# A change to a kernel

A Trainium2 kernel in Tile. Each change is traced through the code before it is run; then its result is given, and at the end why.

## The inputs

From the reference program:

~~~python
D_MODEL = 1024
BATCH = 1
SEQ = 512
DEPTH = 2
CTX_LEN = 256
GRID_W = 64
HEAD_DIM = 64
FOURIER_W = 256
FOURIER_GROUPS = 4
ATTN_HEADS = 6
ATTN_KV_HEADS = 2
ATTN_GROUP = ATTN_HEADS // ATTN_KV_HEADS
ATTN_W = ATTN_HEADS * HEAD_DIM
KV_W = ATTN_KV_HEADS * HEAD_DIM
RWKV_HEADS = 6
RWKV_W = RWKV_HEADS * HEAD_DIM
MIX_W = FOURIER_W + ATTN_W + RWKV_W
WINDOW = 128
BLOCK = 128
ROPE_BASE = 10000.0
DECAY_LORA = 64
ICLR_LORA = 64
GATE_LORA = 128
CONV_W = 3
FFN_DIM = 2752
N_MOD = 9
NORM_EPS = 1e-6
GN_EPS = 64e-5
IN_WIDTHS = (FOURIER_W, ATTN_W, KV_W, KV_W, RWKV_W, RWKV_W, RWKV_W, DECAY_LORA, DECAY_LORA, ICLR_LORA, ICLR_LORA, GATE_LORA)
IN_W = FOURIER_W + ATTN_W + 2 * KV_W + 3 * RWKV_W + 2 * DECAY_LORA + 2 * ICLR_LORA + GATE_LORA
kernel_name = 'hybrid_fourier_swa_rwkv7_prefix_dit'
_drawn_inputs = setup_inputs
def setup_inputs(seed: int = 0) -> dict:
    key = jax.random.key(seed)
    ks = jax.random.split(key, 32)
    L, D, F = DEPTH, D_MODEL, FFN_DIM
    f32 = jnp.float32
    def nrm(i, shape, scale):
        return jax.random.normal(ks[i], shape, f32) * scale
    return {
        'x': nrm(0, (BATCH, SEQ, D), 1.0),
        'c': nrm(1, (BATCH, D), 1.0),
        'ctx': nrm(2, (BATCH, CTX_LEN, D), 1.0),
        'c_ctx': nrm(3, (D,), 1.0),
        'mod_w': nrm(4, (L, D, N_MOD * D), 0.5 * D ** -0.5),
        'mod_b': nrm(5, (L, N_MOD * D), 0.02),
        'norm_g': 1.0 + nrm(6, (L, 6, D), 0.05),
        'ffn1_wi': nrm(7, (L, D, 2 * F), D ** -0.5),
        'ffn1_wo': nrm(8, (L, F, D), F ** -0.5),
        'mix_w_in': nrm(9, (L, D, IN_W), D ** -0.5),
        'mix_w_out': nrm(10, (L, MIX_W, D), MIX_W ** -0.5),
        'attn_sink': nrm(11, (L, ATTN_HEADS), 0.5),
        'rwkv_conv': nrm(12, (L, CONV_W, 3 * RWKV_W), 0.2).at[:, CONV_W // 2].add(1.0),
        'rwkv_w0': jax.random.uniform(ks[13], (L, 2, RWKV_W), f32, -6.0, 1.0),
        'rwkv_w2': nrm(14, (L, 2, DECAY_LORA, RWKV_W), 0.1),
        'rwkv_a0': nrm(15, (L, 2, RWKV_W), 0.5),
        'rwkv_a2': nrm(16, (L, 2, ICLR_LORA, RWKV_W), 0.5 * ICLR_LORA ** -0.5),
        'rwkv_g2': nrm(17, (L, GATE_LORA, RWKV_W), GATE_LORA ** -0.5),
        'rwkv_k_k': 0.85 + nrm(18, (L, RWKV_W), 0.05),
        'rwkv_k_a': 1.0 + nrm(19, (L, RWKV_W), 0.05),
        'rwkv_r_k': nrm(20, (L, RWKV_HEADS, HEAD_DIM), 0.1),
        'rwkv_ln_g': 1.0 + nrm(21, (L, RWKV_W), 0.05),
        'rwkv_ln_b': nrm(22, (L, RWKV_W), 0.02),
        'ffn2_wi': nrm(23, (L, D, 2 * F), D ** -0.5),
        'ffn2_wo': nrm(24, (L, F, D), F ** -0.5),
    }
def setup_inputs(seed=0):
    import zlib
    import numpy as np
    out = dict(_drawn_inputs(seed))
    spreads = {}
    factors = {'attn_sink': 64.0,
     'rwkv_w2': 4.426,
     'rwkv_k_k': 15.117,
     'rwkv_k_a': 3.852,
     'rwkv_ln_g': 13.609,
     'rwkv_ln_b': 33.991}
    for name, (base, spread) in spreads.items():
        noise = np.random.default_rng([zlib.crc32(name.encode()), seed]).standard_normal(out[name].shape)
        drawn = base * np.exp(spread * noise) if base else spread * noise
        out[name] = jnp.asarray(drawn.astype(out[name].dtype))
    for name, factor in factors.items():
        out[name] = (out[name] * factor).astype(out[name].dtype)
    return out
~~~

## The kernel

This version passes the check below. Parts that the changes do not touch are left out, as marked.

~~~python
from contextlib import ExitStack
import numpy as np
import concourse.bass as bass
import concourse.tile as tile
from concourse import mybir
F32 = mybir.dt.float32
F32R = mybir.dt.float32r
BF = mybir.dt.bfloat16
AF = mybir.ActivationFunctionType
OP = mybir.AluOpType
AX = mybir.AxisListType
PS = bass.MemoryType.PSUM
DR = bass.MemoryType.DRAM
D, S, CL, DEPTH, FFN = 1024, 512, 256, 2, 2752
NT = S + CL
FT = [(i, min(128, FFN - i)) for i in range(0, FFN, 128)]
LAT = [("l", i) for i in range(4)]
CTX = [("c", i) for i in range(2)]
def r32(ap):
    return ap.bitcast(F32)
TOTAL = {True: 250.0, False: 215.0}
class Net:
    def __init__(self, ctx, tc, a, out):
        self.ctx, self.tc, self.nc, self.a, self.out = ctx, tc, tc.nc, a, out
        nc = self.nc
        P = lambda n, **k: ctx.enter_context(self.pool(n, **k))
# ... lines 27 to 29 left out
        self.dp = P("dram", bufs=1, space=DR)
        self.dma = nc.sync.dma_start
        cp = self.cp
        self.ident = self.const("ident", [128, 128])
        self.eps = cp.tile([128, 1], F32, name="eps")
# ... lines 35 to 40 left out
        self.hT = None
        self.late = []
    marks = None
    def mark(self, label):
        if self.marks is not None:
            self.marks.append((label, self.nc.next_id()))
    def pool(self, name, bufs=1, **k):
        if k.get("space") != DR:
            k["reuse_waits"] = "tile"
        return self.tc.tile_pool(name=name, bufs=bufs, **k)
    def const(self, name, shape, key=None):
        t = self.cp.tile(shape, F32, name=name)
        self.dma(t, self.a[key or name])
        return t
    def layer_params(self, l):
        nc, a = self.nc, self.a
        st = self.xp.tile([128, 128], F32, name="prow", tag="prow", bufs=2)
# ... lines 58 to 64 left out
        ps = self.pst.tile([128, 512], F32, name="pm", tag="m")
        nc.tensor.transpose(ps[:, :128], st, self.ident)
        pc = self.cp.tile([128, 96], F32, name=f"pcol", bufs=2)
        nc.vector.tensor_copy(pc, ps[:, :96])
        return pc
    def cond(self):
        nc = self.nc
        rows = self.xp.tile([16, 128], F32, name="crow", tag="prow", bufs=2)
        self.dma(rows[0:8], self.a["c"][0].rearrange("(k p) -> k p", p=128))
        self.dma(rows[8:16], self.a["c_ctx"].rearrange("(k p) -> k p", p=128))
        sl = self.xp.tile([16, 128], F32, name="crow2", tag="prow", bufs=2)
        nc.scalar.activation(sl, rows, AF.Silu)
        ps = self.pst.tile([128, 512], F32, name="pm", tag="m")
        nc.tensor.transpose(ps[:, :16], sl, self.ident[:16, :16])
        cT = self.cp.tile([128, 16], F32, name="cT")
        nc.vector.tensor_copy(cT, ps[:, :16])
        self.cT = cT
        self.cTz = self.cp.tile([128, 8, 32], F32, name="cTz")
# ... lines 83 to 87 left out
    def behind(self, inst):
        if self.anchor is not None:
            self.tc.add_manual_dep(inst.ins, self.anchor.ins.name, mybir.DependencyInfo(
                mybir.DependencyClass.NoSync, mybir.DependencyReason.DATA), reason="spread over the recurrence")
    def mod_tiles(self, l):
        if l not in self.md:
            self.md[l] = [self.dp.tile([2, D], F32, name=f"md{l}_{m}") for m in range(9)]
            self.mcol[l] = self.cp.tile([128, 2, 9, 8], F32, name="mcol", bufs=2)
    def mod_steps(self, l, m, wp, pf):
# ... lines 97 to 99 left out
        for h in range(2):
            cs = slice(m * D + h * 512, m * D + (h + 1) * 512)
            st = {}
            def part(q, cs=cs, st=st):
                self.mark('mod')
                w = wp.tile([128, 4, 512], F32, name="wmod", bufs=2)
                self.dma(w, self.a["mod_w"][l, q * 512:(q + 1) * 512, cs].rearrange("(k p) c -> p k c", p=128))
                if q == 0:
                    st["ps"] = pf([128, 512])
                for g in range(4):
                    r = slice(32 * g, 32 * g + 32)
                    self.behind(nc.tensor.matmul(st["ps"][r], lhsT=self.cTz[:, 4 * q + g], rhs=w[:, g], start=(q == 0), stop=(q == 1),
                                     tile_position=(0, 32 * g)))
            def total(h=h, cs=cs, st=st):
                self.mark('modt')
                acc = wp.tile([128, 512], F32, name="macc", bufs=1)
# ... lines 116 to 128 left out
    def mod(self, l, ms, stg):
        nc = self.nc
        self.mod_tiles(l)
        ps = self.pst.tile([128, 512], F32, name="pmod", tag="m")
# ... lines 133 to 138 left out
        for kt in range(8):
            ts = []
            for m in ms:
                t = stg.tile([128, D], F32, name="stg", tag="stg")
# ... lines 143 to 155 left out
        pt = self.pst.tile([128, 4, 128], F32, name="pmT", tag="m")
# ... lines 157 to 162 left out
    def norm_cols(self, l, n, m_shift, m_scale):
        nc = self.nc
        pc, mc = self.pcol[l], self.mcol[l]
        A = self.sp.tile([128, 2, 8], F32, name="acol", tag="acol", bufs=2)
        g = pc[:, n * 8:(n + 1) * 8]
        for s in range(2):
            nc.vector.scalar_tensor_tensor(A[:, s], mc[:, s, m_scale], 1.0, g, op0=OP.add, op1=OP.mult)
        return {"l": (A[:, 0], mc[:, 0, m_shift]), "c": (A[:, 1], mc[:, 1, m_shift])}
    def gate_row(self, l, n, m, s, half):
        nc = self.nc
        t = self.xp.tile([128, D], F32, name="grow" + s, tag="grow" + s, bufs=1)
        src = self.md[l][m][(0 if s == "l" else 1), :]
        self.dma(t, bass.AP(tensor=src.tensor, offset=src.offset, ap=[[0, 128], [1, D]]))
        gb = self.rows("gb")
        src = self.a["norm_g"][l, n]
        self.dma(gb, bass.AP(tensor=src.tensor, offset=src.offset, ap=[[0, 128], [1, D]]))
        nc.vector.scalar_tensor_tensor(t, t, half, gb, op0=OP.mult, op1=OP.mult)
        return t
    def rows(self, name="xn"):
        return self.xp.tile([128, D], F32, name=name, tag="xn", bufs=4)
    def rstd(self, x, junk):
        nc = self.nc
        ss = self.sp.tile([128, 1], F32, name="ss")
        nc.scalar.activation(junk, x, AF.Square, accum_out=ss)
        sd = self.sp.tile([128, 1], F32, name="sd")
        nc.scalar.activation(sd, ss, AF.Sqrt, bias=self.eps, scale=1.0 / D)
        rs = self.sp.tile([128, 1], F32, name="rs")
        nc.vector.reciprocal(rs, sd)
        return rs
    def new_h(self):
        self.hT = {}
        for s, n in (("l", S), ("c", CL)):
            for p in ("h", "o"):
                self.hT[s, p] = self.hp.tile([128, 8, n], F32R, name=f"h{s}{p}", tag=f"h{s}{p}")
        self.xn = {}
    def prenorm(self, t, x, cols, xn):
        nc = self.nc
        s, i = t
        rs = self.rstd(x, xn)
        nc.vector.tensor_scalar(xn, x, rs, None, op0=OP.mult)
        self.xn[t] = xn
        if i % 2 == 0:
            return
        self.late.append([2, lambda: self.spread(s, i, cols[s])])
    def flush(self, rest=True):
        for e in self.late:
            e[0] -= 1
        while self.late and (rest or self.late[0][0] == 0):
            self.late.pop(0)[1]()
    def spread(self, s, i, cols):
        nc = self.nc
        A, B = cols
        pair = [self.xn[s, i - 1], self.xn[s, i]]
        n0 = (i - 1) * 128
        for k2 in range(4):
            ps = self.pst.tile([128, 2, 256], F32, name="ptr", tag="a")
            f = self.xp.tile([128, 2, 256], F32, name="hf", tag="hf", bufs=2)
            for k in range(2):
                kt = 2 * k2 + k
                for j in range(2):
                    nc.tensor.transpose(ps[:, k, j * 128:(j + 1) * 128], pair[j][:, kt * 128:(kt + 1) * 128], self.ident)
                nc.scalar.activation(f[:, k], ps[:, k], AF.Identity, bias=B[:, kt:kt + 1], scale=A[:, kt:kt + 1])
            hi, lo = (self.hT[s, p][:, 2 * k2:2 * k2 + 2, n0:n0 + 256] for p in "ho")
            (nc.gpsimd if k2 % 2 else nc.vector).tensor_copy(hi, f)
            nc.vector.tensor_sub(lo, f, r32(hi))
    def load_x(self, t):
        x = self.xp.tile([128, D], F32, name="xt", tag="xt")
        self.dma(x, self.xsrc[t])
        return x
    def start_norm(self, toks, cols):
        self.new_h()
        for t in toks:
            self.prenorm(t, self.load_x(t), cols, self.rows())
            self.flush()
    def residual(self, t, o, grow, xn):
        nc = self.nc
        rs = self.rstd(o, xn)
        x = self.load_x(t)
        nc.vector.scalar_tensor_tensor(o, o, rs, grow, op0=OP.mult, op1=OP.mult)
        nc.vector.tensor_add(x, x, o)
        return x
    def keep_x(self, t, x, name):
        d = self.dp.tile([128, D], F32, name=f"{name}_{t[0]}{t[1]}")
        self.dma(d, x)
        self.xsrc[t] = d
    def split_w(self, srcs, shape):
        nc = self.nc
        t, h, o = (self.rp.tile(shape, dt, name=n, tag=n, bufs=self.ring[n != "stg"])
                   for n, dt in (("stg", F32), ("wh", F32R), ("wo", F32R)))
        i = 0
        for src in srcs:
            if len(shape) == 2:
                self.dma(t[i:i + src.shape[0]], src)
                i += src.shape[0]
            else:
                self.dma(t[:, :, i:i + src.shape[-1]], src)
                i += src.shape[-1]
        nc.scalar.copy(h, t)
        nc.vector.tensor_sub(o, t, r32(h))
        return h, o
    def prod(self, ps, w, s, c0, n):
        j = 0
        for kt in range(8):
            for wp, hp in ((0, "h"), (0, "o"), (1, "h")):
                self.nc.tensor.matmul(ps[:, :n], lhsT=w[wp][:, kt], rhs=self.hT[s, hp][:, kt, c0:c0 + n],
                                      start=(j == 0), stop=(j == 23))
                j += 1
    def ffn(self, l, wi, wo, toks, post, mods=()):
        self.mark('ffn')
        nc, tc = self.nc, self.tc
        ctxs = any(s == "c" for s, _ in toks)
        wi = wi[l].rearrange("(k p) c -> p k c", p=128)
        wo = wo[l]
        mods = list(mods)
        with self.pool("ffn", bufs=1) as fp, self.pool("ring", side="right") as rp:
            self.rp, self.ring = rp, (3, 6)
            acc = {t: fp.tile([128, D], F32, name=f"acc{t[0]}{t[1]}") for t in toks}
            hT = self.hT
            tiles = FT[-1:] + FT[:-1]
            chunks = [tiles[:2]] + [tiles[i:i + 5] for i in range(2, len(tiles), 5)]
            for ci, ch in enumerate(chunks):
                g, units = [], []
                for c0, w in ch:
                    if w == 64:
                        ws = [self.split_w([wi[:, :, c0:c0 + w], wi[:, :, FFN + c0:FFN + c0 + w]], [128, 8, 128])]
                    else:
                        ws = [self.split_w([wi[:, :, c:c + w]], [128, 8, w]) for c in (c0, FFN + c0)]
                    units.append((w, ws))
                def gated(sg, cs, w, pg, pu):
                    if w == 64:
                        r = slice(64, 128)
                        nc.scalar.activation(sg[r, cs], pg[0:64], AF.Silu)
                        nc.vector.tensor_mul(sg[r, cs], sg[r, cs], pg[r])
                    else:
                        nc.scalar.activation(sg[:, cs], pg, AF.Silu)
                        nc.vector.tensor_mul(sg[:, cs], sg[:, cs], pu)
                parts = [("c", 0, CL)] if ctxs else []
                parts += [("l", 0, 256), ("l", 256, 256)] if ci == 0 else [("l", 0, S)]
                n = NT if ctxs else S
                sgs = [acc[t][:, :NT] for t in toks[-2:]] if ci == 0 else [None] * len(units)
                lat = {}
                for group in ([units] if ci == 0 else [[u] for u in units]):
                    for s, c0, m in (parts if ci == 0 else parts[::-1]):
                        for ui, (w, ws) in enumerate(units):
                            if (w, ws) not in group:
                                continue
                            if sgs[ui] is None:
                                sgs[ui] = fp.tile([128, NT], F32, name="sg", bufs=1)
                            sg = sgs[ui]
                            if s == "c":
                                pc = self.pst.tile([128, 2, CL], F32, name="pc", tag="m" if ci == 0 and ui else "c")
                                ps = [pc[:, j] for j in range(2)]
                            else:
                                if ui not in lat:
                                    lat[ui] = [self.pst.tile([128, 512], F32, name="pg", tag="a") for _ in ws]
# ... lines 318 to 322 left out
                for sg, (w, ws) in zip(sgs, units):
                    gh = fp.tile([128, NT], F32R, name="gh", bufs=5)
# ... lines 325 to 330 left out
                    else:
                        go = fp.tile([128, NT], F32R, name="go", bufs=5)
# ... lines 333 to 344 left out
                for t in toks:
                    t0 = t[1] * 128 + (S if t[0] == "c" else 0)
                    for hf in range(2):
                        cs = slice(hf * 512, hf * 512 + 512)
                        ps = self.pst.tile([128, 512], F32, name="po", tag="b")
                        for n, (x, y, r) in enumerate(todo):
                            nc.tensor.matmul(ps, lhsT=x[r, t0:t0 + 128], rhs=y[r, cs], start=(n == 0), stop=(n == len(todo) - 1))
                        if ci == 0:
                            nc.scalar.copy(acc[t][:, cs], ps)
                        else:
                            nc.vector.tensor_add(acc[t][:, cs], acc[t][:, cs], ps)
                    if ci == len(chunks) - 1:
                        self.flush(False)
                        post(t, acc[t])
            self.flush()
    def mixer(self, l, need_ctx):
        nc, tc, a = self.nc, self.tc, self.a
        self.l = l
        self.need_ctx = need_ctx
        win = a["mix_w_in"][l].rearrange("(k p) c -> p k c", p=128)
        hT = self.hT
        with self.pool("mixo", bufs=1) as mo:
            self.mo = mo
            self.sink = mo.tile([128, 2, 6], F32, name="sink")
# ... lines 369 to 371 left out
            w2t = [mo.tile([102, 384], F32, name=f"w2t{z}") for z in range(2)]
# ... lines 373 to 377 left out
            a2t = mo.tile([128, 384], F32, name="a2t")
            self.dma(a2t, a["rwkv_a2"][l].rearrange("z r c -> (z r) c"))
            g2t = mo.tile([128, 384], F32, name="g2t")
            self.dma(g2t, a["rwkv_g2"][l])
            oka = mo.tile([128, 3], F32, name="oka")
            pc = self.pcol[l]
            nc.vector.tensor_scalar(oka, pc[:, 84:87], -0.5, 1.0, op0=OP.mult, op1=OP.add)
            sel = mo.tile([128, 3, 6], F32, name="sel")
            self.dma(sel, a["sel"])
            self.zgd = self.dp.tile([128, NT], F32, name=f"zgd{l}")
            self.mixd = self.dp.tile([128, 8, NT], F32, name=f"mixd{l}")
            self.part = [self.dp.tile([128, D], F32, name=f"part{l}_{i}") for i in range(6)]
            self.rw = dict(w2t=w2t, a2t=a2t, g2t=g2t, oka=oka, sel=sel)
            bones = mo.tile([128, 128], F32, name="bones")
            self.dma(bones, a["bones"])
            self.rkd = self.dp.tile([128, 6, NT], F32, name=f"rkd{l}")
            self.bvd = self.dp.tile([128, 3, NT], F32, name=f"bvd{l}")
            self.vtd = self.dp.tile([2, 64, 12, 3, 64], F32, name=f"vtd{l}")
            self.qd = self.dp.tile([128, 3, NT], F32, name=f"qd{l}")
            self.twd = self.dp.tile([2, 102, NT], F32, name=f"twd{l}")
            self.zad = self.dp.tile([128, NT], F32, name=f"zad{l}")
            wm = mo.tile([128, 2, 128], F32, name="wm")
            self.dma(wm, a["wmask"])
            kf = mo.tile([128, NT], F32, name="kf")
            vt = mo.tile([128, 6, 128], F32, name="vt")
            self.att = (wm, kf, vt)
            with self.pool("ring", side="right") as rp, self.pool("psi", bufs=1, space=PS) as pi:
                self.rp, self.ring = rp, (3, 3)
                self.at = lambda shape, name="at": pi.tile(shape, F32, name=name, tag="at", bufs=5)
                def load(c0):
                    return self.split_w([win[:, :, c:c + w] for c, w in (c0 if isinstance(c0, list) else [(c0, 128)])], [128, 8, 128])
                def proj(c0, ctxs=True, w=None, pcx=None):
                    w = w or load(c0)
                    pl = pi.tile([128, 512], F32, name="pil", tag="pil", bufs=2)
                    for c in (0, 256) if pcx is not None else (0,):
                        self.prod(pl[:, c:], w, "l", c, 256 if pcx is not None else S)
                    if ctxs and pcx is None:
                        pcx = pi.tile([128, 512], F32, name="pic", tag="pic", bufs=1)
                        self.prod(pcx, w, "c", 0, CL)
                    return pl, pcx[:, :CL] if ctxs else None
                self.mark('inp')
                for z in range(2):
                    t = rp.tile([102, 384], F32, name="selT", bufs=1)
                    self.dma(t[96:102], a["selT"])
                    nc.gpsimd.tensor_mul(w2t[z][96:102], w2t[z][96:102], t[96:102])
                tw = [rp.tile([(102, 65)[z], NT], F32, name=f"tw{z}", bufs=1) for z in range(2)]
                def unit_keys():
                    parts = ((0, 512), (512, 256))
                    ss = [self.at([128, 512]) for _ in parts]
                    for p in range(3):
                        sq = rp.tile([128, NT], F32, name="sqk", tag="t3", bufs=2)
                        nc.scalar.activation(sq, ck[p], AF.Square, scale=pc[:, 81 + p:82 + p])
                        for q, (c0, w) in zip(ss, parts):
                            nc.tensor.matmul(q[96:102, :w], lhsT=sel[:, p], rhs=sq[:, c0:c0 + w], start=(p == 0), stop=(p == 2))
                    rk = tw[0][96:102]
                    for q, (c0, w) in zip(ss, parts):
                        nc.vector.tensor_scalar(rk[:, c0:c0 + w], q[96:102, :w], 1e-24, None, op0=OP.max)
                    nc.scalar.activation(rk, rk, AF.Sqrt)
                    nc.vector.reciprocal(rk, rk)
                    self.dma(self.twd[0, 96:102], rk)
                def conv(i, cv, ctxs, **first):
                    pl, pcx = proj(896 + 128 * i, ctxs=ctxs, **first)
                    w = [pc[:, 48 + 9 * j + i:49 + 9 * j + i] for j in range(3)]
                    for ps, c in ((pl, cv[:, :S]), (pcx, cv[:, S:])):
                        if ps is None:
                            continue
                        nc.scalar.mul(c, ps, w[1])
                        nc.vector.scalar_tensor_tensor(c[:, 1:], ps[:, :-1], w[0], c[:, 1:], op0=OP.mult, op1=OP.add)
                        nc.vector.scalar_tensor_tensor(c[:, :-1], ps[:, 1:], w[2], c[:, :-1], op0=OP.mult, op1=OP.add)
                    return cv
                n = NT if need_ctx else S
                ck, first = [], []
                for p in range(3):
                    w = load(896 + 128 * (3 + p))
                    first.append(dict(w=w, pcx=self.at([128, 512])))
                    self.prod(first[-1]["pcx"], w, "c", 0, CL)
                for p in range(3):
                    ck.append(conv(3 + p, rp.tile([128, NT], F32, name=f"ck{p}", bufs=1), True, **first[p]))
                    self.dma(self.rkd[:, 3 + p], ck[p])
                unit_keys()
                self.fourier(l, proj, need_ctx)
                self.mark('inp')
                pl, pcx = proj(2048)
                for z in range(2):
                    nc.scalar.activation(tw[z][0:64, :S], pl[z * 64:(z + 1) * 64], AF.Tanh)
                    nc.scalar.activation(tw[z][0:64, S:], pcx[z * 64:(z + 1) * 64], AF.Tanh)
                    nc.gpsimd.memset(tw[z][64:65], 1.0)
                    self.dma(self.twd[z, :65], tw[z][:65])
                pl, pcx = proj(2176)
                za = rp.tile([128, NT], F32, name="za", tag="t3", bufs=2)
# ... lines 468 to 471 left out
                zg = rp.tile([128, NT], F32, name="zg", tag="t3", bufs=2)
# ... lines 473 to 479 left out
                for p in range(3):
                    r = conv(p, rp.tile([128, NT], F32, name="r", bufs=1), need_ctx)
                    self.dma(self.rkd[:, p, :n], r[:, :n])
                    v = conv(6 + p, rp.tile([128, NT], F32, name="v", bufs=1), True)
                    vk = rp.tile([128, 6, 2, 64], F32, name="vk", tag="t3", bufs=2)
# ... lines 485 to 500 left out
    def qkv(self, l, proj, need_ctx):
        self.mark('qkv')
        nc, at, rp = self.nc, self.at, self.rp
        wm, kf, vt = self.att
        cos = rp.tile([128, S], F32, name="cos", bufs=1)
        sin = rp.tile([128, S], F32, name="sin", bufs=1)
        perm = rp.tile([128, 128], F32, name="perm", bufs=1)
# ... lines 508 to 510 left out
        def rope(ps, dst):
            raw = rp.tile([128, S], F32, name="raw", bufs=2)
            nc.scalar.copy(raw, ps)
            p2 = at([128, S])
            nc.tensor.matmul(p2, lhsT=perm, rhs=raw, start=True, stop=True)
            nc.vector.tensor_mul(dst, raw, cos)
            nc.vector.tensor_mul(raw, p2, sin)
            nc.gpsimd.tensor_add(dst, dst, raw)
        pl, pcx = proj(640)
        rope(pl, kf[:, :S])
        nc.scalar.copy(kf[:, S:], pcx)
        vf = rp.tile([128, NT], F32, name="vf", tag="t3", bufs=2)
        pl, pcx = proj(768)
# ... lines 524 to 530 left out
        for i in range(3):
            pl, pcx = proj([(256 + 64 * i, 64), (256 + 64 * (3 + i), 64)], ctxs=need_ctx)
            q = rp.tile([128, NT], F32, name="q", tag="t3", bufs=2)
# ... lines 534 to 538 left out
    def attention(self, need_ctx, at):
# ... lines 540 to 542 left out
        def scores(b, i, kv):
# ... lines 544 to 550 left out
            if kv == 0:
                q = ap.tile([128, 128], F32, name="q", bufs=2)
# ... lines 553 to 555 left out
            den = ap.tile([128, 4], F32, name="den", bufs=2)
            mx = ap.tile([128, 3], F32, name="mx", bufs=2)
# ... lines 558 to 574 left out
            p = ap.tile([128, 640], F32, name="pr", bufs=2)
# ... lines 576 to 586 left out
        def outputs(b, i, kv):
# ... lines 588 to 590 left out
            pb = ap.tile([128, 640], F32, name="ptb", bufs=1)
# ... lines 592 to 602 left out
            ob = ap.tile([128, 128], F32, name="ob", bufs=2)
# ... lines 604 to 612 left out
    def fourier(self, l, proj, need_ctx):
        self.mark('fou')
        nc, tc, at = self.nc, self.tc, self.at
        nt = 6 if need_ctx else 4
        with self.pool("fou", side="right") as fp:
            ch = fp.tile([128, 256], F32, name="chan")
            self.dma(ch, self.a["dftc"])
            tl = fp.tile([128, 2, 4, S], F32, name="dftl")
            self.dma(tl, self.a["dftl"])
            if need_ctx:
                tcx = fp.tile([128, 2, 2, CL], F32, name="dftx")
                self.dma(tcx, self.a["dftx"])
            for g in range(2):
                f = fp.tile([128, NT], F32, name="f", bufs=2)
                pl, pcx = proj(128 * g, ctxs=need_ctx)
                nc.scalar.copy(f[:, :S], pl)
                if need_ctx:
                    nc.scalar.copy(f[:, S:], pcx)
                zz = fp.tile([128, nt, 256], F32, name="zz")
                for t in range(0, nt, 2):
                    p = at([128, 2, 256])
                    for j in range(2):
                        nc.tensor.matmul(p[:, j], lhsT=f[:, (t + j) * 128:(t + j + 1) * 128], rhs=ch, start=True, stop=True)
                    nc.scalar.copy(zz[:, t:t + 2], p)
                for s, t0, n, tab in (("l", 0, 4, tl), ("c", 4, 2, None)):
                    if s == "c":
                        if not need_ctx:
                            continue
                        tab = tcx
                    w = n * 128
                    p = at([128, 512])
                    k = 0
                    for t in range(n):
                        for cs in range(2):
                            nc.tensor.matmul(p[:, :w], lhsT=zz[:, t0 + t, cs * 128:(cs + 1) * 128], rhs=tab[:, cs, t],
                                             start=(k == 0), stop=(k == 2 * n - 1))
                            k += 1
                    o = fp.tile([128, 512], F32, name="fo", bufs=1)
                    nc.vector.tensor_copy(o[:, :w], p[:, :w])
                    self.dma(self.mixd[:, g, t0 * 128:t0 * 128 + w], o[:, :w])
    def rwkv(self, l, need_ctx):
        self.mark('rw')
        nc, tc, a = self.nc, self.tc, self.a
        R = self.rw
        w2t, pc = R["w2t"], self.pcol[l]
        kappa = float(np.exp(np.float64(-0.5)))
        with self.pool("rw", bufs=1) as rp, self.pool("psr", bufs=1, space=PS) as pp:
            pa = lambda shape: pp.tile(shape, F32, name="pa", tag="pa", bufs=2)
            pb = lambda shape: pp.tile(shape, F32, name="pb", tag="pb", bufs=2)
            pz = lambda shape: pp.tile(shape, F32, name="pz", tag="pz", bufs=1)
            at = lambda shape: pp.tile(shape, F32, name="at", tag="at", bufs=2)
            pf = lambda shape: pp.tile(shape, F32, name="pf", tag="pf", bufs=1)
            cst = {}
            for n, shape in (("tri", [128, 2, 128]), ("mkb", [128, 2, 64]), ("mka", [128, 2, 128]), ("mko", [128, 2, 64]),
                             ("cen", [128, 128]), ("eye2", [128, 64])):
                cst[n] = rp.tile(shape, F32, name=n)
                self.dma(cst[n], a[n])
            sel = R["sel"]
            gneps = rp.tile([128, 1], F32, name="gneps")
            nc.vector.memset(gneps, 64e-5)
            hka = rp.tile([128, 3], F32, name="hka")
            nc.vector.tensor_scalar(hka, pc[:, 84:87], 0.5, None, op0=OP.mult)
            ha0 = rp.tile([128, 6], F32, name="ha0")
# ... lines 676 to 680 left out
            DX, AtB, BtB, KI = ([rp.tile([128, n, 128], F32, name=f"{nm}{i}") for i in range(2)]
                                for nm, n in (("DX", 12), ("AtB", 4), ("BtB", 4), ("KI", 4)))
            QB = rp.tile([128, 12, 128], F32, name="QB")
# ... lines 684 to 687 left out
            pace = {"work": 0.0, "next": 0.0, "busy": False}
            def mm(o, w, r, st=True, sp=True):
                inst = nc.tensor.matmul(o, lhsT=w, rhs=r, start=st, stop=sp)
                k, m, n = w.shape[0], int(np.prod(w.shape[1:])), int(np.prod(r.shape[1:]))
                pace["work"] += 4 * max(m, n / 2 if k == m == 64 else n) / 2400
                if not pace["busy"] and pace["work"] >= pace["next"]:
                    pace["busy"], self.anchor = True, inst
                    pump(pace["work"] / total)
                    pace["busy"], self.anchor = False, None
            def newZ(gi):
                if gi not in Z:
                    Z[gi] = rp.tile([128, 4, 3, 2, 64], F32, name="Z", bufs=1)
                return Z[gi]
            def stage_a(gi, z, t0, want_y):
                self.mark(f"A{gi}")
                W = 128 if want_y else 64
                MG = rp.tile([128, 3, 4, 2, 128], F32, name="MG", bufs=2)
                HB = self.hp.tile([128, 4096], F32, name="HB", tag=("hlh", "hlo")[gi % 2])
                BL, AA = (HB[:, i:i + 1536].rearrange("q (p c n) -> q p c n", p=3, c=4) for i in (0, 1536))
                LAB = HB[:, 3072:3840].rearrange("q (u n) -> q u n", n=64)
# ... lines 708 to 711 left out
                kr = rp.tile([128, 6, 256], F32, name="kr", bufs=1)
                self.dma(kr[:, i0:], self.rkd[:, i0:, t0:t0 + 256])
                tw = rp.tile([102, 256], F32, name="tw", bufs=1)
# ... lines 715 to 717 left out
                za = rp.tile([128, 256], F32, name="za", bufs=1)
                self.dma(za[zs], self.zad[zs, t0:t0 + 256])
                HC = self.hp.tile([128, 2048], F32, name="HC", tag=("hch", "hco")[gi % 2])
# ... lines 721 to 728 left out
                for p in range(3):
# ... lines 730 to 734 left out
                    ep = rp.tile([128, 4, 65], F32, name="ep", bufs=2)
                    em = rp.tile([128, 256], F32, name="em", bufs=2)
# ... lines 737 to 742 left out
                    kn = rp.tile([128, 256], F32, name="kn", bufs=2)
                    nc.vector.tensor_mul(kn, k, pn)
                    av = rp.tile([128, 256], F32, name="av", bufs=2)
                    nc.scalar.activation(av, ps[:, 1], AF.Tanh, bias=ha0[:, 3 * z + p:3 * z + p + 1], scale=0.5)
                    MR = rp.tile([128, 4, 128], F32, name="MR", bufs=2)
# ... lines 748 to 756 left out
                    kd = rp.tile([128, 256], F32, name="kd", bufs=2)
# ... lines 758 to 791 left out
            def stage_v(gi, t0):
                zt = newZ(gi)
                for h, rr in halves:
                    self.dma(zt[halves[1 - h][1], :, :, h, :], self.vtd[h, :, t0 // 64:t0 // 64 + 4])
            def stage_b(gi, z):
                self.mark(f"B{gi}")
                G = sets[gi]
                LAB = G["LAB"]
                HC = G["HC"]
                NM = HC[:, :768].rearrange("q (u n) -> q u n", n=64)
                LB, XB = (HC[:96, i:i + 256].rearrange("q (t s) -> q t s", t=16) for i in (768, 1024))
                nc.gpsimd.tensor_mul(NM, LAB, cst["mko"][:, z][:, None, :].to_broadcast([128, 12, 64]))
                blocks = [(hb, slice(hb * 16, hb * 16 + 16), slice(hb % 4 * 16, hb % 4 * 16 + 16)) for hb in range(8)]
                d0 = self.dp.tile([8, 12, 16, 16], F32, name=f"d0_{l}_{gi}")
# ... lines 806 to 821 left out
                d1 = self.dp.tile([8, 12, 16, 16], F32, name=f"d1_{l}_{gi}")
                self.dma(d1.rearrange("g u a b -> (g u) (a b)"), XB.rearrange("p a b -> p (a b)"))
                X = DX[gi % 2]
# ... lines 825 to 827 left out
            def stage_c(gi, z, want_y):
                self.mark(f"C{gi}")
                G = sets[gi]
                MG, D, AA, BL, NM = (G[n] for n in ("MG", "D", "AA", "BL", "NM"))
                W = 128 if want_y else 64
                for u0 in (0, 6):
# ... lines 834 to 837 left out
                    for h, rr in halves:
                        nc.scalar.copy(QB[rr, u0:u0 + 6, rr], ps[rr])
                def prod(w, r, p):
                    ps = pb([128, 4, 128])
                    for c in range(4):
                        mm(ps[:, c, :W], w[:, 4 * p + c], r[:, c, :W])
                    return ps[:, :, :W]
                U = {}
# ... lines 846 to 848 left out
                for it in range(3):
                    for p in range(3):
                        ps = prod(QB, U[p], p)
                        U[p] = rp.tile([128, 4, 128], F32, name="U", bufs=3)
# ... lines 853 to 863 left out
            def chain(gi, z, t0, want_y, more):
# ... lines 865 to 873 left out
                for si, c in enumerate(order):
# ... lines 875 to 880 left out
                    if si == 3:
                        carry[z] = rp.tile([128, 3, 64], F32, name=f"S{z}", bufs=1)
# ... lines 883 to 887 left out
                if want_y:
                    first = t0 not in ys
                    if first:
                        ys[t0] = rp.tile([128, 3, 256], F32, name="y", bufs=2)
# ... lines 892 to 936 left out
            def pre(gi):
                z, t0, wy, _ = groups[gi]
                stage_a(gi, z, t0, wy)
                stage_v(gi, t0)
                stage_b(gi, z)
# ... lines 942 to 954 left out
            def atts(n):
                while units and nu - len(units) < n:
                    units.pop(0)()
# ... lines 958 to 983 left out
    def wout(self, rp, stg, l, k, cs, name):
        nc, wo = self.nc, self.a["mix_w_out"][l]
        n = cs.stop - cs.start
        t = rp.tile([128, n], F32, name=stg, bufs=2 if n == D else 1)
# ... lines 988 to 993 left out
        w = [rp.tile([128, n], F32R, name=f"{name}{j}") for j in range(2)]
# ... lines 995 to 997 left out
    def split_mix(self, rp, src, n, bufs):
        nc = self.nc
        x = rp.tile([128, n, 128], F32, name="om", bufs=bufs)
        self.dma(x, src)
        m = rp.tile([128, n, 128], F32R, name="omh", bufs=bufs)
        nc.scalar.copy(m, x)
        lo = x.bitcast(F32R)
        nc.gpsimd.tensor_sub(lo, x, r32(m))
        return m, lo
    def out_part(self, qt, t, fl, pf):
        self.mark('outp')
        nc, rp, l = self.nc, fl["op"], self.l
# ... lines 1010 to 1013 left out
        ps = pf([128, 256])
# ... lines 1015 to 1019 left out
        o = rp.tile([128, 256], F32, name="oo", bufs=1)
        nc.scalar.copy(o, ps)
        self.dma(self.part[t][:, cs], o)
    def out_proj(self, l, need_ctx, post):
        self.mark('out')
        nc, tc = self.nc, self.tc
        with self.pool("ring", side="right") as rp:
            ws = [self.wout(rp, "stg", l, k, slice(0, D), f"w{k}") for k in range(5, 8)]
            for t in (CTX if need_ctx else []) + [LAT[i] for i in (2, 3, 0, 1)]:
# ... lines 1029 to 1033 left out
                o = rp.tile([128, D], F32, name="o", bufs=2)
                self.dma(o, self.part[t0 // 128])
                for hf in range(2):
                    cs = slice(hf * 512, hf * 512 + 512)
                    ps = self.pst.tile([128, 512], F32, name="po", tag="b")
# ... lines 1039 to 1043 left out
                    nc.vector.tensor_add(o[:, cs], o[:, cs], ps)
                self.flush(False)
                post(t, o)
            self.flush()
    def main(self):
        st = ExitStack()
        self.xp = st.enter_context(self.pool("x", bufs=2))
        ps = st.enter_context(self.pool("ps", bufs=1, space=PS))
        bufs = {"a": 4, "b": 2, "c": 1, "m": 1}
        class PT:
            def tile(self, shape, dt, name, tag):
                return ps.tile(shape, dt, name=name, tag=tag, bufs=bufs[tag])
        self.pst = PT()
        return st
    def stager(self, rp):
        net = self
        class R:
            def tile(self, shape, dt, name, tag):
                return rp.tile(shape, dt, name=name, tag=tag, bufs=net.ring[0])
        return R()
    def run(self, stop=None):
        tc, nc, a = self.tc, self.nc, self.a
        self.pcol, self.grow = {}, {}
        done = object()
        def grows(l, n, m, streams, half):
            for s in streams:
                self.grow[s] = self.gate_row(l, n, m, s, half)
        def mods(l, *ms):
            return lambda rp: self.mod(l, ms, self.stager(rp))
        def after(nxt, first):
            st = {}
            def post(t, o):
                xn = self.rows()
                x = self.residual(t, o, self.grow[t[0]], xn)
                if stop == first:
                    d = self.out[0, t[1] * 128:(t[1] + 1) * 128, :]
                    if t[0] == "l":
                        self.dma(d, x)
                    return
                if nxt is None:
                    self.dma(self.out[0, t[1] * 128:(t[1] + 1) * 128, :], x)
                    return
                if not st:
                    self.new_h()
                    st["c"] = self.norm_cols(*nxt)
                if not (t[0] == "c" and first == f"x1_{DEPTH - 1}"):
                    self.keep_x(t, x, first)
                self.prenorm(t, x, st["c"], xn)
            return post
        with self.main():
            self.cond()
            self.pcol[0] = self.layer_params(0)
            with self.pool("ms", bufs=4) as mp:
                self.mod(0, (0, 1), mp)
            self.start_norm(CTX + LAT, self.norm_cols(0, 0, 0, 1))
            hooks = [mods(0, 2, 3), mods(0, 4),
                     lambda rp: grows(0, 1, 2, "lc", 0.5)]
            self.ffn(0, a["ffn1_wi"], a["ffn1_wo"], CTX + LAT, after((0, 2, 3, 4), "x1_0"), hooks)
        if stop == "x1_0":
            return
        for l in range(DEPTH):
            lastl = l == DEPTH - 1
            toks = LAT if lastl else CTX + LAT
            ss = "l" if lastl else "lc"
            tail = ExitStack()
            tp = tail.enter_context(self.pool("tail", side="right"))
            self.tail = [tp.tile([128, 3, 256], F32R, name=f"tail{j}") for j in range(2)]
            self.mixer(l, not lastl)
            with self.main():
# ... lines 1113 to 1120 left out
                else:
                    def h0(rp):
                        self.pcol[l + 1] = self.layer_params(l + 1)
                    hooks = [h0, lambda rp: grows(l, 5, 8, ss, 0.5)]
                    self.ffn(l, a["ffn2_wi"], a["ffn2_wo"], toks, after((l + 1, 0, 0, 1), f"x3_{l}"), hooks)
                    if stop == f"x3_{l}":
                        return
                    self.ffn(l + 1, a["ffn1_wi"], a["ffn1_wo"], CTX + LAT, after((l + 1, 2, 3, 4), f"x1_{l + 1}"),
                             [lambda rp: grows(l + 1, 1, 2, "lc", 0.5)])
                    if stop == f"x1_{l + 1}":
                        return
def consts():
    f = np.float32
    c = {"ident": np.eye(128, dtype=f)}
    n_freq = 16
    inv = (f(10000.0) ** (-np.arange(n_freq, dtype=f) / f(n_freq))).astype(f)
    row = np.repeat(np.arange(S // 64), 64).astype(f)
    col = np.tile(np.arange(64), S // 64).astype(f)
    ang = np.concatenate([row[:, None] * inv, col[:, None] * inv], -1).astype(f)
    co, si = np.cos(ang).astype(f).T, np.sin(ang).astype(f).T
    c["ropec"] = np.concatenate([co, co] * 2, 0)
    c["ropes"] = np.concatenate([-si, si] * 2, 0)
    p = np.arange(128)
    c["perm"] = (p[:, None] == (p[None] ^ 32)).astype(f)
    q, k = p[:, None], p[None]
    c["wmask"] = np.stack([np.where(k >= q, 0, -1e30), np.where(k <= q, 0, -1e30)], 1).astype(f)
    def dft(n):
        t = 2 * np.pi * (np.outer(np.arange(n), np.arange(n)) % n) / n
        return np.cos(t), np.sin(t)
    cc, cs = dft(64)
    z = np.zeros((64, 64))
    c["dftc"] = np.concatenate([np.block([[cc, z], [z, cc]]), np.block([[cs, z], [z, cs]])], 1).astype(f)
    for nm, n in (("dftl", S), ("dftx", CL)):
        a, b = dft(n)
        t = np.stack([a, -b]) / np.sqrt(n * 64.0)
        c[nm] = t.reshape(2, n // 128, 128, n).transpose(2, 0, 1, 3).astype(f)
    same = (q // 64) == (k // 64)
    c["tri"] = np.stack([same & (q <= k), same & (q >= k)], 1).astype(f)
    s, t = (p % 64)[:, None], np.arange(64)[None]
    r, t = (p % 64)[:, None], np.arange(64)[None]
    strict = [t < r, t > r]
    c["mkb"] = np.stack([r <= t, r >= t], 1).astype(f)
    one = np.ones((64, 64))
    c["mka"] = np.stack([np.block([[one, m[:64]], [m[:64], one]]) for m in strict], 1).astype(f)
    c["eye2"] = (r == t).astype(f)
    c["mko"] = np.stack([m & (r // 16 != t // 16) for m in strict[::-1]], 1).astype(f)
    c["bones"] = same.astype(f)
    c["cen"] = (np.eye(128) - same / 64.0).astype(f)
    h = np.arange(6)
    c["sel"] = (2 * np.arange(3)[None, :, None] + (p // 64)[:, None, None] == h).astype(f)
    c["selT"] = c["sel"].transpose(2, 1, 0)
    c["sel4"] = (((p % 32)[:, None] == np.arange(2)) | (p == 2)[:, None]).astype(f)
    c["eye16"] = np.tile(np.eye(16, dtype=f).reshape(1, 256), (96, 1))
    return {n: np.ascontiguousarray(v, dtype=f) for n, v in c.items()}
_INS = ['x', 'c', 'ctx', 'c_ctx', 'mod_w', 'mod_b', 'norm_g', 'ffn1_wi', 'ffn1_wo', 'mix_w_in', 'mix_w_out',
        'attn_sink', 'rwkv_conv', 'rwkv_w0', 'rwkv_w2', 'rwkv_a0', 'rwkv_a2', 'rwkv_g2', 'rwkv_k_k', 'rwkv_k_a',
        'rwkv_r_k', 'rwkv_ln_g', 'rwkv_ln_b', 'ffn2_wi', 'ffn2_wo']
def build(inputs, stop=None):
# ... lines 1179 to 1181 left out
    data = {n: np.ascontiguousarray(inputs[n]) for n in _INS}
    data.update(consts())
    for name, v in data.items():
        arrays[f"in_{name}_dram"] = v
        args[name] = nc.dram_tensor(f"in_{name}_dram", v.shape, mybir.dt.from_np(v.dtype), kind="ExternalInput").ap()
    out = nc.dram_tensor("out_0_dram", (1, S, D), F32, kind="ExternalOutput").ap()
# ... lines 1188 to 1190 left out
def kernel(**inputs):
    from concourse.bass_utils import run_bass_kernel_spmd as _run
    nc, arrays = build(inputs)
    r = _run(nc, [arrays], core_ids=[0])
    return r.results[0]["out_0_dram"]
~~~

## The check

Each version is built for the chip and then run in the instruction-level simulator with its race detector on. The run must end, and the outputs must be finite and agree with the reference within bounds. A version can fail by a data race, a semaphore race, a deadlock, NaN or inf, wrong values, a read of memory that it has not written, or a refusal by the build. The simulator fills memory that was never written with NaN and refuses most reads of bytes that still belong to an earlier tile. Tile gives a tile its slot at its first write; tiles of one tag take their slots in the order in which the code first writes them, while other ready work may be reordered; a deadlock over slots is found when the kernel is built.

## Change 1, to the kernel above

~~~diff
--- before.py
+++ after.py
@@ -194,7 +194,7 @@
         for s, n in (("l", S), ("c", CL)):
             for p in ("h", "o"):
                 self.hT[s, p] = self.hp.tile([128, 8, n], F32R, name=f"h{s}{p}", tag=f"h{s}{p}")
-        self.xn = {}
+        self.xn, self.pairs = {}, []
     def prenorm(self, t, x, cols, xn):
         nc = self.nc
         s, i = t
@@ -203,6 +203,8 @@
         self.xn[t] = xn
         if i % 2 == 0:
             return
+        if s == "l":
+            self.pairs.append((i - 1) * 128)
         self.late.append([2, lambda: self.spread(s, i, cols[s])])
     def flush(self, rest=True):
         for e in self.late:
@@ -267,7 +269,7 @@
                 self.nc.tensor.matmul(ps[:, :n], lhsT=w[wp][:, kt], rhs=self.hT[s, hp][:, kt, c0:c0 + n],
                                       start=(j == 0), stop=(j == 23))
                 j += 1
-    def ffn(self, l, wi, wo, toks, post, mods=()):
+    def ffn(self, l, wi, wo, toks, post, mods=(), early=None):
         self.mark('ffn')
         nc, tc = self.nc, self.tc
         ctxs = any(s == "c" for s, _ in toks)
@@ -277,7 +279,6 @@
         with self.pool("ffn", bufs=1) as fp, self.pool("ring", side="right") as rp:
             self.rp, self.ring = rp, (3, 6)
             acc = {t: fp.tile([128, D], F32, name=f"acc{t[0]}{t[1]}") for t in toks}
-            hT = self.hT
             tiles = FT[-1:] + FT[:-1]
             chunks = [tiles[:2]] + [tiles[i:i + 5] for i in range(2, len(tiles), 5)]
             for ci, ch in enumerate(chunks):
@@ -297,12 +298,14 @@
                         nc.scalar.activation(sg[:, cs], pg, AF.Silu)
                         nc.vector.tensor_mul(sg[:, cs], sg[:, cs], pu)
                 parts = [("c", 0, CL)] if ctxs else []
-                parts += [("l", 0, 256), ("l", 256, 256)] if ci == 0 else [("l", 0, S)]
+                parts += [("l", c0, 256) for c0 in self.pairs] if ci == 0 else [("l", 0, S)]
                 n = NT if ctxs else S
                 sgs = [acc[t][:, :NT] for t in toks[-2:]] if ci == 0 else [None] * len(units)
                 lat = {}
                 for group in ([units] if ci == 0 else [[u] for u in units]):
                     for s, c0, m in (parts if ci == 0 else parts[::-1]):
+                        if (s, c0) == ("l", self.pairs[1]):
+                            self.flush()
                         for ui, (w, ws) in enumerate(units):
                             if (w, ws) not in group:
                                 continue
@@ -356,7 +359,20 @@
                     if ci == len(chunks) - 1:
                         self.flush(False)
                         post(t, acc[t])
-            self.flush()
+            if early:
+                sg = fp.tile([128, NT], F32, name="sg", bufs=1)
+                early(sg)
+                self.flush()
+    def early_keys(self, l, raw):
+        nc = self.nc
+        win = self.a["mix_w_in"][l].rearrange("(k p) c -> p k c", p=128)
+        self.kcd = self.dp.tile([128, NT], F32, name=f"kcd{l}")
+        for p in range(3):
+            w = self.split_w([win[:, :, 1280 + 128 * p:1408 + 128 * p]], [128, 8, 128])
+            ps = self.pst.tile([128, 512], F32, name="pc", tag="c")
+            self.prod(ps, w, "c", 0, CL)
+            nc.scalar.copy(raw[:, p * CL:(p + 1) * CL], ps[:, :CL])
+        self.dma(self.kcd, raw)
     def mixer(self, l, need_ctx):
         nc, tc, a = self.nc, self.tc, self.a
         self.l = l
@@ -406,8 +422,8 @@
                 self.at = lambda shape, name="at": pi.tile(shape, F32, name=name, tag="at", bufs=5)
                 def load(c0):
                     return self.split_w([win[:, :, c:c + w] for c, w in (c0 if isinstance(c0, list) else [(c0, 128)])], [128, 8, 128])
-                def proj(c0, ctxs=True, w=None, pcx=None):
-                    w = w or load(c0)
+                def proj(c0, ctxs=True, pcx=None):
+                    w = load(c0)
                     pl = pi.tile([128, 512], F32, name="pil", tag="pil", bufs=2)
                     for c in (0, 256) if pcx is not None else (0,):
                         self.prod(pl[:, c:], w, "l", c, 256 if pcx is not None else S)
@@ -435,8 +451,8 @@
                     nc.scalar.activation(rk, rk, AF.Sqrt)
                     nc.vector.reciprocal(rk, rk)
                     self.dma(self.twd[0, 96:102], rk)
-                def conv(i, cv, ctxs, **first):
-                    pl, pcx = proj(896 + 128 * i, ctxs=ctxs, **first)
+                def conv(i, cv, ctxs, pcx=None):
+                    pl, pcx = proj(896 + 128 * i, ctxs=ctxs, pcx=pcx)
                     w = [pc[:, 48 + 9 * j + i:49 + 9 * j + i] for j in range(3)]
                     for ps, c in ((pl, cv[:, :S]), (pcx, cv[:, S:])):
                         if ps is None:
@@ -446,13 +462,11 @@
                         nc.vector.scalar_tensor_tensor(c[:, :-1], ps[:, 1:], w[2], c[:, :-1], op0=OP.mult, op1=OP.add)
                     return cv
                 n = NT if need_ctx else S
-                ck, first = [], []
+                ck = []
+                kc = rp.tile([128, NT], F32, name="kc", tag="t3", bufs=2)
+                self.dma(kc, self.kcd)
                 for p in range(3):
-                    w = load(896 + 128 * (3 + p))
-                    first.append(dict(w=w, pcx=self.at([128, 512])))
-                    self.prod(first[-1]["pcx"], w, "c", 0, CL)
-                for p in range(3):
-                    ck.append(conv(3 + p, rp.tile([128, NT], F32, name=f"ck{p}", bufs=1), True, **first[p]))
+                    ck.append(conv(3 + p, rp.tile([128, NT], F32, name=f"ck{p}", bufs=1), True, pcx=kc[:, p * CL:(p + 1) * CL]))
                     self.dma(self.rkd[:, 3 + p], ck[p])
                 unit_keys()
                 self.fourier(l, proj, need_ctx)
@@ -1044,7 +1058,6 @@
                     nc.vector.tensor_add(o[:, cs], o[:, cs], ps)
                 self.flush(False)
                 post(t, o)
-            self.flush()
     def main(self):
         st = ExitStack()
         self.xp = st.enter_context(self.pool("x", bufs=2))
@@ -1098,7 +1111,8 @@
             self.start_norm(CTX + LAT, self.norm_cols(0, 0, 0, 1))
             hooks = [mods(0, 2, 3), mods(0, 4),
                      lambda rp: grows(0, 1, 2, "lc", 0.5)]
-            self.ffn(0, a["ffn1_wi"], a["ffn1_wo"], CTX + LAT, after((0, 2, 3, 4), "x1_0"), hooks)
+            self.ffn(0, a["ffn1_wi"], a["ffn1_wo"], CTX + LAT, after((0, 2, 3, 4), "x1_0"), hooks,
+                     lambda raw: self.early_keys(0, raw))
         if stop == "x1_0":
             return
         for l in range(DEPTH):
@@ -1126,7 +1140,7 @@
                     if stop == f"x3_{l}":
                         return
                     self.ffn(l + 1, a["ffn1_wi"], a["ffn1_wo"], CTX + LAT, after((l + 1, 2, 3, 4), f"x1_{l + 1}"),
-                             [lambda rp: grows(l + 1, 1, 2, "lc", 0.5)])
+                             [lambda rp: grows(l + 1, 1, 2, "lc", 0.5)], lambda raw: self.early_keys(l + 1, raw))
                     if stop == f"x1_{l + 1}":
                         return
 def consts():
~~~

### Trace

1. The diff, in order.
 - `new_h`: adds an empty list `self.pairs`.
 - `prenorm`: appends 0 or 256 to it at each odd latent tile.
 - `ffn` signature and body: gains `early`; drops the local `hT`.
 - `ffn` parts: the chunk-0 latent column order now comes from `self.pairs`, and `self.flush()` runs before the second pair (PSUM tag "a", tag "hf", hT columns).
 - `ffn` end: the unconditional flush becomes an `early(sg)` plus flush, only if `early` is given (tag "sg", 768 columns).
 - `early_keys`: new; ring tags stg/wh/wo, PSUM tag "c", DRAM tile `kcd{l}`.
 - `proj`/`conv`: lose `w`; `pcx` may now be an SBUF slice.
 - `mixer`: `kc` in tag "t3" is loaded from `kcd`; three "at" tiles go.
 - `out_proj`: loses its final flush.
 - `run`: passes `early_keys` to the two ffn1 calls.

2. `pairs` values. `start_norm(CTX + LAT, ...)` calls `prenorm` for c0, c1, l0..l3, so l1 appends 0 and l3 appends 256: [0, 256]. After `out_proj` the order is 2, 3, 0, 1, giving [256, 0]. After ffn2 with `CTX + LAT` it is [0, 256]. Two entries always exist before `self.pairs[1]` is read, and the two column ranges cover 512.

3. What remains pending when a flush is dropped? Run of `out_proj` with ctx: post(c1) appends [2, spread c]; `flush(False)` before l2 makes it 1, before l3 makes it 0 and pops it. post(l3) appends the 256 pair; before l0 it is 1, before l1 it pops. post(l1) appends the pair at 0, which stays pending. For ffn2 by the same count the pair at 256 stays. Without ctx the count for the latent pairs is unchanged. So exactly the second entry of `pairs` is pending.

4. Is it written before the next `ffn` reads it? Chunk 0 goes through c, then `pairs[0]`, then `pairs[1]`; on the last, `if (s, c0) == ("l", self.pairs[1]): self.flush()` stands before the unit loop. The spread therefore precedes in program order the matmuls on those columns, and Tile orders the read after the write. In later chunks the part is ("l", 0, S); with `pairs[1]` equal to 0 the test matches, but `late` is empty, since posts run only in the last chunk's token loop, after its parts. That closes the read of unwritten hT.

5. Do the spread's operands live that long? The lambda holds `cols[s]`, and reads `self.xn` and `self.hT` when called. Both dictionaries are replaced by `new_h` at the earliest in the first post of the next ffn, long after the flush. `xn` tiles sit in `self.xp`, open across all of `main()`; neither the out_proj ring nor the closed "ffn" pool holds them. Could "xn" (4 slots) be reused early by `gb` in a gate_row hook? In the printed loop, no `rows()` call stands between the ffn start and the flush. The hook call is in lines left out; the gaps inside the parts loop (318 to 322) and after it (325 to 344) leave its place unprinted. Two of four slots are held by the pair, so a single `gb` would fit even then. `acol` has two slots and the next `norm_cols` is in a later post.

6. PSUM tag "a", 4 slots. In chunk 0 `lat` holds one `pg` for the 64-wide unit and two for the 128-wide unit: 3 tiles, kept from the first latent part to the second. The spread now asks for four `ptr` tiles between. Can this deadlock? One slot is free; ptr0 takes it, its two activations finish without depending on any pg, and the slot passes to ptr1, ptr2, ptr3. Slots come from a free pool, so no ptr has to wait for the slot of pg0. "hf" has two slots and likewise drains itself. After that the second part's matmuls run. This is tight, but no cycle exists.

7. Accumulation in `pg`: the second part's `start` clears bits of the whole bank. The Trainium skill's PSUM page says only bits are cleared, not data; the first 256 columns were already finished with `stop`, and nothing adds to them later. The same holds for either order of `pairs`.

8. `early_keys`. Context hT is written by then: posts go c0, c1, l0, l1, and the c spread pops before post(l1). `prod(ps, w, "c", 0, CL)` reads the new hT, normalised with `(l, 2, 3, 4)`, which is the mixer's input. Columns: 896 + 128·(3+p) = 1280 + 128p, matching for p = 0, 1, 2 (1280, 1408, 1536). `raw` slices 0:256, 256:512, 512:768 fill all 768 columns before `self.dma(self.kcd, raw)`. Tag "sg" has one slot; its prior tile's readers are in the last chunk's gating, already traced and independent of these keys. The ring pool is still open because the `if early` block lies inside the `with`. The wh/wo slots held by the last `todo` are released by matmuls that precede; three new pairs fit the rotation. Tag "c" has one 2 KiB bank, written and copied in turn. The pending latent spread follows in `self.flush()`, so the mixer starts with all four hT tiles complete.

9. Mixer. `kc` is loaded from `self.kcd`, set by the ffn1 of the same layer: layer 0 by the first call, layer 1 by `early_keys(l + 1, raw)`. A DRAM tile's write and read are ordered by Tile. `proj` with `pcx=kc[:, ...]` runs two 256-column products into `pl` and returns the slice. In `conv`, `nc.scalar.mul(c, ps, w[1])` and the vector operations read SBUF instead of PSUM, legal on both engines, with both inputs starting at partition 0, so the Vector page's quadrant rule is kept. Tag "t3" has two slots: `kc` plus sqk0; sqk1 can take a slot once `kc`'s last conv or sqk0's matmuls finish, neither of which depends on sqk1.

10. Other users of `proj(w=)`: the printed calls in fourier and qkv give only `c0` and `ctxs`. The removed local `hT` in ffn has no printed user; lines 318 to 322 and others are left out, so no claim is made there. The last ffn2 has `nxt is None`, leaves `late` empty, and needs no final flush.

11. Weighing. No fault follows from the printed lines. The riskiest new access is the second latent half of hT, filled late inside chunk 0 while three of four "a" banks are held; it is closed by `self.flush()` ahead of the unit loop and by the fourth bank cycling alone. The remaining risk is slot scheduling around that bank. The forecast is that the version passes.

Verdict before the run: it passes the check (chance of passing: 84 in 100).

### Result

The version passed the check.

## Why change 1 passed

A near version read memory that it had not written, or went out of bounds:

~~~text
RuntimeError: Attempt to read data for sbuf tensor hlh_11593 (id: 1201) accessed memory that's potentially conflicting with
  - HB_9028 (line 718, 
~~~

From that version to this one:

~~~diff
--- before.py
+++ after.py
@@ -195,5 +195,5 @@
             for p in ("h", "o"):
                 self.hT[s, p] = self.hp.tile([128, 8, n], F32R, name=f"h{s}{p}", tag=f"h{s}{p}")
-        self.xn = {}
+        self.xn, self.pairs = {}, []
     def prenorm(self, t, x, cols, xn):
         nc = self.nc
@@ -204,4 +204,6 @@
         if i % 2 == 0:
             return
+        if s == "l":
+            self.pairs.append((i - 1) * 128)
         self.late.append([2, lambda: self.spread(s, i, cols[s])])
     def flush(self, rest=True):
@@ -278,5 +280,4 @@
             self.rp, self.ring = rp, (3, 6)
             acc = {t: fp.tile([128, D], F32, name=f"acc{t[0]}{t[1]}") for t in toks}
-            hT = self.hT
             tiles = FT[-1:] + FT[:-1]
             chunks = [tiles[:2]] + [tiles[i:i + 5] for i in range(2, len(tiles), 5)]
@@ -298,5 +299,5 @@
                         nc.vector.tensor_mul(sg[:, cs], sg[:, cs], pu)
                 parts = [("c", 0, CL)] if ctxs else []
-                parts += [("l", 0, 256), ("l", 256, 256)] if ci == 0 else [("l", 0, S)]
+                parts += [("l", c0, 256) for c0 in self.pairs] if ci == 0 else [("l", 0, S)]
                 n = NT if ctxs else S
                 sgs = [acc[t][:, :NT] for t in toks[-2:]] if ci == 0 else [None] * len(units)
@@ -304,5 +305,5 @@
                 for group in ([units] if ci == 0 else [[u] for u in units]):
                     for s, c0, m in (parts if ci == 0 else parts[::-1]):
-                        if (s, c0) == ("l", 256):
+                        if (s, c0) == ("l", self.pairs[1]):
                             self.flush()
                         for ui, (w, ws) in enumerate(units):
~~~

The easiest place to break is chunk 0 after `out_proj`. That method now ends without `self.flush()`, and it posts latent tiles in the order 2, 3, 0, 1. The spread of columns 256 to 511 is popped before the last post, so the spread of columns 0 to 255 is still pending when the next `ffn` starts.

The near version always took `("l", 0, 256), ("l", 256, 256)` and flushed only at `("l", 256)`. Its first latent part therefore read columns 0 to 255 of the new `hlh` tile before the spread that writes them. That tile shares its tag with `HB` (`tag=("hlh", "hlo")[gi % 2]`), so those columns still held `HB` bytes. The message names this pair, `hlh_11593` against `HB_9028`; its text is cut, so the exact columns are likely, not printed.

Here `self.pairs` records the order, [256, 0] after `out_proj`. `for c0 in self.pairs` reads the finished half first, and `if (s, c0) == ("l", self.pairs[1])` flushes before the other. The code and the checker's rule against reading an earlier tile's bytes decide it. The kernel before the change was protected by the unconditional `self.flush()` at the end of `out_proj`.

The trace in hindsight. The forecast was right. Steps 2 to 4 decided it: the counts of pending spreads, [256, 0] after `out_proj`, and the flush placed before the second pair. The near version's message bears out the pending half. The trace did not mention that `HB` shares the `hlh` tag, which is why the near version was caught on an earlier tile's bytes. Parts of steps 5, 7, 8 and 10 rest on left-out lines: the hook call, the `pg` matmuls, the contents of `todo`, and the arguments of the last ffn2. The pass settles the slot doubts about tags "a", "sg" and "t3" for the build and simulator; nothing was run on a chip.

To carry over. When a final flush is moved into the next consumer, work out which piece is still pending for each producer's order, and check that the consumer reads that piece last and flushes just before it.
